# A change to a kernel

A Trainium2 kernel in raw Bass. Each change is traced through the code before it is run; then its result is given, and at the end why.

## The inputs

From the reference program:

~~~python
D_MODEL = 1024
BATCH = 1
SEQ = 512
DEPTH = 1
HEAD_DIM = 64
RWKV_HEADS = 8
RWKV_DIM = RWKV_HEADS * HEAD_DIM
LORA_W = 64
LORA_A = 64
LORA_G = 128
RWKV_COLS = 3 * RWKV_DIM + LORA_W + LORA_A + LORA_G
ATTN_PATTERNS = ((128, 1), (512, 4), (2048, 16))
ATTN_HEADS_PER_GROUP = 4
ATTN_HEADS = ATTN_HEADS_PER_GROUP * len(ATTN_PATTERNS)
ATTN_DIM = ATTN_HEADS * HEAD_DIM
ATTN_COLS = 3 * ATTN_DIM
ATTN_OUT_DIM = ATTN_HEADS_PER_GROUP * HEAD_DIM
ROT_DIM = HEAD_DIM // 4
ROPE_THETA = 500000.0
N_BRANCH = 2
IN_COLS = RWKV_COLS + ATTN_COLS + N_BRANCH * D_MODEL
MOE_GROUPS = 4
EXPERTS_PER_GROUP = 8
N_EXPERTS = MOE_GROUPS * EXPERTS_PER_GROUP
TOP_K_INNER = 2
D_EXPERT = D_MODEL // 2
MOE_BLOCK = 128
NORM_EPS = 1e-6
GN_EPS = 64e-5
DEPTH_2 = 2
CHUNK = 64
N_HEADS_A = 8
N_IDX_HEADS = 8
D_IDX = 64
TOPK_MAX = 256
Q_BLOCK = 128
N_HEADS_B = 8
N_PAST_CHUNKS = 8
BAND = (N_PAST_CHUNKS + 1) * CHUNK
REL_LO = -(CHUNK - 1)
REL_HI = 256
N_REL = REL_HI - REL_LO + 1
EPS = 1e-6
def setup_inputs(seed=0):
    out = dict(first_inputs(seed))
    for name, value in second_inputs(seed + 1).items():
        if name != "x":
            out[name + "_2"] = value
    return out
def setup_inputs(seed=0):
    import zlib
    import numpy as np
    out = dict(_drawn_inputs(seed))
    spreads = {}
    factors = {'gn_w': 2.832,
     'q_norm_g': 8.0,
     'k_norm_g': 8.0,
     'b_merge': 4.344,
     'b_router_group': 4.395,
     'b_router_expert': 3.527,
     'g_mix_2': 8.0,
     'b_in_2': 7.071,
     'qn_a_2': 8.0,
     'kn_a_2': 8.0,
     'qn_b_2': 8.0,
     'kn_b_2': 8.0,
     'rel_bias_2': 8.0,
     'g_ffn_2': 6.74}
    for name, (base, spread) in spreads.items():
        noise = np.random.default_rng([zlib.crc32(name.encode()), seed]).standard_normal(out[name].shape)
        drawn = base * np.exp(spread * noise) if base else spread * noise
        out[name] = jnp.asarray(drawn.astype(out[name].dtype))
    for name, factor in factors.items():
        out[name] = (out[name] * factor).astype(out[name].dtype)
    return out
~~~

## The kernel

This version passes the check below. Parts that the changes do not touch are left out, as marked.

~~~python
import itertools
from contextlib import ExitStack
import numpy as np
import concourse.bass as bass
from concourse import mybir
F32 = mybir.dt.float32
I32 = mybir.dt.int32
F32R = mybir.dt.float32r
BF16 = mybir.dt.bfloat16
ALU = mybir.AluOpType
ACT = mybir.ActivationFunctionType
AX = mybir.AxisListType.X
M, AD, SU, MX = ALU.mult, ALU.add, ALU.subtract, ALU.max
COPY, EXP, SIG, SQRT, SQUARE = ACT.Copy, ACT.Exp, ACT.Sigmoid, ACT.Sqrt, ACT.Square
NEG = -1e30
SENT = -3e38
# ... lines 17 to 37 left out
def constants():
# ... lines 39 to 66 left out
    near = np.abs(p - (np.arange(384)[None, :] - 128)) <= 64
# ... lines 68 to 76 left out
    def up(self, name, *label, by=1):
        self.counts[name] = self.counts.get(name, 0) + by
        if label:
            self.also(name, *label)
        return self.handle(name), by
# ... lines 82 to 84 left out
        assert label not in self.points, label
        self.points[label] = (name, self.counts.get(name, 0))
    def at(self, *label):
        if not self.known:
            return None, 0
        name, value = self.known[label]
        return self.handle(name), value
    def now(self, name):
        return self.handle(name), self.counts.get(name, 0)
# ... lines 94 to 104 left out
class Engine:
    def __init__(self, e):
        self.e, self.seen = e, {}
    def wait_ge(self, sem, value):
        if value > 0 and self.seen.get(id(sem), 0) < value:
            self.seen[id(sem)] = value
            self.e.wait_ge(sem, value)
    def branch(self, flag):
        return self.e.If(self.e.value_load(flag, min_val=0, max_val=1024) > 0)
    def matmul(self, *a, **k):
        return self.e.matmul(*a, **k)
    def transpose(self, *a, **k):
        return self.e.transpose(*a, **k)
    def activation(self, *a, **k):
        return self.e.activation(*a, **k)
    def tensor_tensor(self, *a, **k):
        return self.e.tensor_tensor(*a, **k)
# ... lines 122 to 131 left out
    def tensor_copy(self, *a, **k):
        return self.e.tensor_copy(*a, **k)
    def reciprocal(self, *a, **k):
        return self.e.reciprocal(*a, **k)
# ... lines 136 to 157 left out
HP = [slice(0, 64), slice(64, 128)]
NW, NH = 4, 3
BASE = 16512
AT_CON, AT_COLB, AT_SMALL, AT_X, AT_H, AT_RING, AT_HALF, AT_FREE, TOP = (0, 1808, 2096, 2816, 6912, 15104, 19200, 25344,
# ... lines 162 to 164 left out
def program(nc, T, out):
    ctx = ExitStack()
    marks = Marks(nc, ctx)
    up, landed, also, at, now = marks.up, marks.landed, marks.also, marks.at, marks.now
    psum = ctx.enter_context(nc.psum_tensor("psum", [128, 8, 512], F32))
    def bank(i):
        return psum[:, i, :]
    def sb(name, lo, *shape, dt=F32):
        n = int(np.prod(shape))
        words = n if dt is not BF16 else n // 2
        assert lo >= 0 and lo + words <= TOP, (name, lo, words)
        assert dt is not F32R or lo % 16 == 0, name
        t = nc.alloc_sbuf_tensor_at(name, [128, n], dt, offset=BASE + 4 * lo)
        return shaped(t[:, :], shape)
    class Area:
        def __init__(self, lo, hi=TOP):
            self.lo, self.hi = lo, hi
        def __call__(self, name, *shape, dt=F32):
            self.lo += -self.lo % (16 if dt is F32R else 8)
            a = sb(name, self.lo, *shape, dt=dt)
            n = int(np.prod(shape))
            self.lo += n if dt is not BF16 else n // 2
            assert self.lo <= self.hi, (name, self.lo, self.hi)
            return a
# ... lines 189 to 198 left out
    g8 = small("g8", 5)
# ... lines 200 to 204 left out
    def K(name, lo=0, hi=None):
        o, w = CONS[name]
        return con[:, o + lo:o + (w if hi is None else hi)]
    def col(name, i, n=1):
        return colb[:, COLS[name][0] + i:COLS[name][0] + i + n]
    ident, ist = K("ident"), K("ist")
# ... lines 211 to 232 left out
    LAST_WOVEN = len(tiles) - 1
# ... lines 234 to 241 left out
    for L in range(2):
# ... lines 243 to 268 left out
    US = rk("US", 14, 512)
# ... lines 270 to 280 left out
    U = sb("U", rk.lo, 14, 514)
# ... lines 282 to 299 left out
        SL.append(dict(lw=s[0], cum=s[1], a=s[2], e3=s[3], t1=s[4], Aa=s[5], Bb=s[6], Kt=s[7], An=s[8], e1=s[9],
                       MakT=s[0], Dm=s[1], Dt=s[2], Lt=s[3], R0=s[4], D2=s[5], Dt2=s[6], D4=s[7], R1=s[9],
                       QT=s[2], GT=s[6], H=s[1], KV=s[5]))
# ... lines 303 to 312 left out
    Y_BANK, ADA_BANK = 6, 7
    def piece(d, name):
        return G_[d][name] if name in OUTS else SL[d][name]
    oH = [sb(f"oH{n}", AT_FREE + n * 512, 512, dt=F32R) for n in range(2)]
    oL = [sb(f"oL{n}", AT_FREE + 1024 + n * 512, 512, dt=F32R) for n in range(2)]
# ... lines 318 to 326 stand in the diff
    glog = [sb(f"glog{i}", AT_FREE + 16384 + 2048 * i, 4, 512) for i in range(4)]
    mH, mL = sb("mH", AT_H, 8, 512, dt=F32R), sb("mL", AT_H + 4096, 8, 512, dt=F32R)
    mbuf = {"m1": (glog, sb("m1mF", AT_FREE + 16384 + 8192, 4, 512))}
    W_AT = (AT_FREE + 8192, AT_FREE + 12288, AT_FREE, AT_FREE + 4096, AT_RING, AT_HALF, AT_H + 4096, AT_FREE + 16384)
    wslot = [sb(f"wslot{i}", lo, 4096) for i, lo in enumerate(W_AT)]
    hT = sb("hT", AT_H, 8, 512)
    xn2 = sb("xn2", W_AT[7], 4, 1024)
    Sel = sb("Sel", W_AT[7] + 4096, 4, 32 * SLOTS, dt=BF16)
    ex = Area(W_AT[7] + 8192, TOP - 288)
# ... lines 336 to 350 left out
    YH, YL = [sb(f"Y{n}", AT_H + 2048 + 1024 * i, 1024, dt=F32R) for i, n in enumerate("HL")]
# ... lines 352 to 357 left out
    def turn_bank(j):
        return 7 if j else 6
# ... lines 360 to 365 left out
    b2.lo = AT_FREE + 8192
# ... lines 367 to 391 left out
    TURN_BANKS, OUT_BANKS, GATE_BANKS = (4, 5), (6, 7), (2, 3)
    class Attention:
# ... lines 394 to 411 left out
        def joint(self, u):
            return 2 * (self.span[u][1] - self.span[u][0]) <= 512
        def alone(self, u):
            return self.jobs[self.units[u][0]]["key"][0] == "b"
        def end(self, u):
            if 0 <= u < self.n and self.last(u) and self.jobs[self.units[u][0]]["end"]:
                return self.jobs[self.units[u][0]]
# ... lines 419 to 428 stand in the diff
    def values1(kind, hp, b, h, n):
        hd = 2 * hp + h
        if kind == "near":
            V, c = (Vrow, b + n if b == 0 else b - 1 + n) if b in (0, 3) else (Vmid, b - 1 + n)
            return V[:, c, hd * 64:hd * 64 + 64]
        return Vres[:, b, n * 256 + hd * 64:n * 256 + hd * 64 + 64]
    def attention1_order():
        turns = [0]
# ... lines 437 to 447 stand in the diff
            if t + 1 < N1:
                yield "score", t + 1
            if t < N1:
                yield "fill", t
                yield "exp", t
            if t in BETWEEN:
                yield BETWEEN[t]
            if 0 <= t - LAG1 < N1:
# ... lines 456 to 463 stand in the diff
            for tb in range(4):
                w = (tb + 1) * 128
                qs = slice(tb * 128, tb * 128 + 128)
                if kind == "a":
                    piece_ = (qaT[:, hp, qs], kaT[:, 0, 0:w], (sel[tb], sel[tb]), [[va[:, c, :] for c in range(tb + 1)]] * 2)
# ... lines 469 to 474 left out
                jobs.append(dict(pieces=[piece_], c=tb * 128, out=o, first=tb == 0, end=tb == 3, tb=tb, hp=hp,
                                 key=(kind, hp), acc=hp % 2))
    A2 = []
    for L in range(2):
# ... lines 479 to 485 left out
    TURNS = [("An", "Aa"), ("Bn", "Bb"), ("Kn", "Kt")]
# ... lines 487 to 489 left out
        for n, (tag, ci, ch) in enumerate(WOVEN):
# ... lines 491 to 496 left out
        who, ci, ch = WOVEN[n]
# ... lines 498 to 511 left out
        after = {(0, 0): [("tables",)],
                 (0, 1): [("U", 0), ("shift", 12), ("shift", 13)],
                 (1, 0): [("x",)],
                 (1, 1): [("lora", 0, 0, 0)],
                 (1, 2): [("lora", 0, 0, 1), ("early", 0, 0, "cum")],
                 (1, 3): [("U", 1), ("lora", 0, 1, 0), ("shift", 4), ("kk", 0, "squares")],
# ... lines 518 to 526 left out
        for ci, ch in enumerate(G_rkv):
# ... lines 528 to 530 left out
    def recurrence_order():
# ... lines 532 to 549 left out
        for pr in range(4):
# ... lines 551 to 582 left out
                    if pr < 3:
                        yield from more()
                if pr == 3 and s in (2, 4):
                    yield ("mods", "mods_out")[s // 2 - 1],
                yield from event(False)
# ... lines 588 to 594 stand in the diff
    HEADS = {"qi": (Zq, 8, 1), "ki": (ks[:, :, 128:192], 1, 0), "ka": (ks[:, :, 0:64], 1, 0), "qa": (vb, 8, 2),
             "qb": (Zq, 8, 3), "kb": (vb, 8, 4)}
    def head_steps(ci):
        norm = [("square", 0), ("square", 1), ("rsqrt",), ("scale", 0), ("scale", 1)]
        if ci == 1:
            return [("rope", "qi")] + [("turn", "qi", j) for j in range(4)]
        if ci == 0:
            return ([("index",), ("rope", "ki"), ("twice", "ki"), ("turn", "ki", 0)] + [(x[0], "ka", *x[1:]) for x in norm] +
# ... lines 603 to 606 left out
        if ci in (3, 4):
# ... lines 608 to 617 left out
        for ci, ch in enumerate(G_proj[L]):
# ... lines 619 to 645 left out
    def beside(L):
        steps, by_step = list(gate_steps(L)), {}
# ... lines 648 to 652 left out
    def tensor_program(pe):
        free = {b: [] for b in range(8)}
        def clear(b):
            for label in free[b]:
                pe.wait_ge(*at(*label))
        def x_of(k):
            return hH[:, k, :], hL[:, k, :]
        def gemm(tag, ci, ch, banks, stay, pair, ready=None):
            for ti in range(len(ch.tiles)):
                yield from gemm_tile(tag, ci, ch, ti, banks, stay, pair, ready)
        def gemm_tile(tag, ci, ch, ti, banks, stay, pair, ready=None):
# ... lines 664 to 669 left out
        def gemm_bank(tag, ci, ch, ti, j, banks, stay, pair, ready=None):
# ... lines 671 to 735 left out
        def turned(o, x):
# ... lines 737 to 775 left out
        def rw_prep(pr, d, i):
            b = CHAIN_BANKS[d][i % 2]
            if 5 <= i < 8:
                name, src = TURNS[i - 5]
# ... lines 780 to 814 left out
        def rw_loop(pr, d, s, part):
# ... lines 816 to 819 left out
            Y = bank(Y_BANK)
# ... lines 821 to 859 left out
        def rw_gated(pr):
# ... lines 861 to 868 left out
        def rw_turned(pr):
# ... lines 870 to 884 left out
        def attention(A):
# ... lines 886 to 894 left out
            def turn_p(u):
                n, (lo, hi) = A.units[u][0], A.span[u]
                for h in range(2):
# ... lines 898 to 904 left out
                    j.then_inc(*up("at_pe", A.tag, "t", u, h))
                    free[b] = [(A.tag, "pt", u, 0 if A.joint(u) else h)]
            def out(u):
# ... lines 908 to 921 left out
                m.then_inc(*up("at_pe", A.tag, "o", u))
                if A.end(u):
# ... lines 924 to 926 left out
                    pe.wait_ge(*at(A.tag, "inv", job["key"]))
# ... lines 928 to 932 left out
                    m.then_inc(*up("at_pe", A.tag, "sums", job["key"]))
# ... lines 934 to 945 left out
        def a1_score(u):
            kind, hp, b = UNITS1[u]
            banks = SCORE1[u % 2]
            for x in banks:
                clear(x)
# ... lines 951 to 962 stand in the diff
        def a1_turn1(u, b):
            clear(b)
            pe.wait_ge(*at("a1", "e", u, 1))
            for h in range(2):
                for n in range(2):
                    i = pe.transpose(bank(b)[:, 256 * h + 128 * n:256 * h + 128 * n + 128],
                                     S1[:, u % NS1, h, 128 * n:128 * n + 128], ident)
            i.then_inc(*up("at_pe", "a1", "t", u))
            free[b] = [("a1", "pt", u)]
        def a1_out(u):
            kind, hp, b = UNITS1[u]
            x = OUT_BANKS[hp]
            if b == 0:
                clear(x)
# ... lines 977 to 979 left out
            for n in range(2):
                for h in range(2):
                    i = pe.matmul(bank(x)[HP[h], keys1(kind, b)], values1(kind, hp, b, h, n),
                                  PT1[:, u % NP1, h, 128 * n:128 * n + 128], start=n == 0, stop=n == 1)
# ... lines 984 to 1007 stand in the diff
                run(gemm(tag, ("p", n), prod, (GEMM_BANKS, SIDE_BANKS)[n % 2], "weights", (Xa, Xb)[br],
                         (ready_a, ready_b)[br]))
            for n, ch in enumerate(wo):
                run(gemm(tag, ("w", n), ch, (GEMM_BANKS, SIDE_BANKS)[n], "tokens", lambda k: (mH[:, k, :], mL[:, k, :]),
                         lambda k: (tag, "mL", k)))
        def route():
            for b in range(4):
                clear(b)
# ... lines 1016 to 1165 left out
        def projection(L):
            tag, n_side = f"p{L}", 0
            ready = {"ki": "twice", "ka": "twice", "qi": "rope", "qa": "rope", "qb": "scale", "kb": "scale"}
            for step, *args in projection_order(L):
# ... lines 1170 to 1178 left out
                if step == "score":
# ... lines 1180 to 1191 left out
                    i.then_inc(*up("side_pe", tag, "score", tb, hp))
# ... lines 1193 to 1203 left out
        handlers = {"rkv": rkv_tile, "kk": rw_kk, "lora": rw_lora, "values": rw_values, "prep": rw_prep, "bonus": rw_bonus,
                    "loop": rw_loop, "gated": rw_gated, "turned": rw_turned, "gemm": rw_gemm,
                    "turn": a1_turn, "mods": lambda: modulation(0)}
        for step, *args in recurrence_order():
            if step in handlers:
# ... lines 1209 to 1215 stand in the diff
        merge("m1", lambda k: (yH[k], yL[k]), lambda k: (oH[k], oL[k]), lambda k: ("yL", k),
              lambda k: ("a1", "oL", ("g", k)))
        norm("n2", xn2)
        route()
        expert_in(0)
# ... lines 1221 to 1236 left out
        for L in range(2):
# ... lines 1238 to 1257 left out
    def scalar_program(ac):
        done = [0]
        def split_to(n, last=LAST_WOVEN):
            while done[0] <= min(n, last):
# ... lines 1262 to 1265 left out
                ac.activation(tile_view(halfH[half_of[m]], m), tile_view(ring[ring_of[m]], m),
                              COPY).then_inc(*up("split_act", "hsplit", m))
# ... lines 1268 to 1270 left out
        def norm(tag, xn, ht, scale, ready, first_tile, last):
# ... lines 1272 to 1285 left out
            if tag == "n2":
                for k in range(1, 8, 2):
                    ac.wait_ge(*at(tag, "turn", k))
                    ac.activation(hT[:, k, :], bank(SIDE_BANKS[k % 4]), COPY,
                                  scale=scale(k)).then_inc(*up("norm_act", tag, "ht", k))
# ... lines 1291 to 1325 left out
        def rw_early(pr, d, x):
# ... lines 1327 to 1331 left out
            if x == "cl":
                ac.wait_ge(*at("ev", pr, d, "cl"))
                ac.activation(s["lw"], s["lw"], EXP, scale=-DECAY).then_inc(*up(A, "ev", pr, d, "elw"))
        def rw_prep(pr, d, i):
            if 5 <= i < 8:
# ... lines 1337 to 1339 left out
                ac.activation(piece(d, name), bank(CHAIN_BANKS[d][i % 2]),
                              COPY).then_inc(*up(f"rw_act{d}", "ev", pr, d, name))
            elif i >= 14 and PRODS[i - 14][0] in BY_ACT:
                name = PRODS[i - 14][0]
                ac.wait_ge(*at("pe", pr, d, name))
                ac.activation(piece(d, name), bank(CHAIN_BANKS[d][i % 2]),
                              COPY).then_inc(*up(f"rw_act{d}", "ev", pr, d, name))
# ... lines 1347 to 1350 left out
        def rw_turned(pr):
            ac.wait_ge(*at("y_turned", pr))
            ac.activation(yH[pr], bank(CHAIN_BANKS[1][1]), COPY).then_inc(*up("rw_act", "yH", pr))
# ... lines 1354 to 1357 left out
        def rw_spill(n, j):
            tag, ci, ch = WOVEN[n]
            ac.wait_ge(*at(tag, ci, j))
            if tag in "qk":
# ... lines 1362 to 1366 left out
                ac.activation(Zst[:, j, 0:ch.w], b, COPY).then_inc(*up("ev_act", "a1", tag, ci, "z", j))
# ... lines 1368 to 1370 left out
            ac.activation(o, bank(GEMM_BANKS[j])[:, 0:ch.w], COPY).then_inc(*up("ev_act", tag, ci, "out", j))
            ac.wait_ge(*at(tag, ci, "out", j))
            keep(gate_rows[ci, j] if tag == "g" else v_rows[j * 128:(j + 1) * 128, 512 * ci:512 * ci + ch.w], o, tag, ci, j)
        def staged(w):
            m = spilled[0]
            if m > 1:
                ac.wait_ge(*at("spilled", m - 2))
            return stage[m % 2][:, 0:w]
        def keep(dst, o, *label):
            m = spilled[0]
            ac.dma_start(dst, o).then_inc(*landed(f"spill{m % 2}", "spilled", m))
            also(f"spill{m % 2}", "kept", *label)
            spilled[0] += 1
        def a1_ms(who, ci):
            ac.wait_ge(*at("a1", who, ci, "ms"))
# ... lines 1386 to 1398 stand in the diff
            ac.wait_ge(*at(*ready))
            if sq_free[t % 2]:
                ac.wait_ge(*at(*sq_free[t % 2]))
            ac.activation(sq[:, t % 2, 0:64 * H], Z[:, t, :], SQUARE).then_inc(*up("hd_act", tag, who, "sq", t))
            sq_free[t % 2] = (tag, who, "ss", t)
# ... lines 1404 to 1406 left out
        def turned_out(tag, who, j, b, OT, g):
# ... lines 1408 to 1410 left out
            ac.wait_ge(*at("g8"))
            if g is None:
                ac.activation(OT[:, j, :], bank(b), COPY).then_inc(*up("hd_act", tag, who, "o", j))
            else:
                ac.activation(OT[:, j, :], bank(b), COPY, scale=g).then_inc(*up("hd_act", tag, who, "o", j))
        def attention(A):
            for t in range(A.n + A.lag + 5):
                yield t
                if t < A.n and A.last(t):
                    n = A.units[t][0]
                    ac.wait_ge(*at(A.tag, "nm", n))
                    if n >= 8:
                        ac.wait_ge(*at(A.tag, "sums", A.jobs[n // 4 * 4 - 5]["key"]))
                    for h in range(2):
                        S = A.S[:, n % A.n_s, h, 0:A.width[n]]
                        ac.activation(S, S, EXP, bias=A.nm[:, n % A.n_s, h:h + 1],
                                      accum_out=A.l[:, n % 8, h:h + 1]).then_inc(*up("at_act", A.tag, "e", n, h))
                u = t - A.lag
                if 0 <= u < A.n:
# ... lines 1430 to 1432 left out
                    ac.wait_ge(*at(A.tag, "t", u, int(A.joint(u))))
                    if A.joint(u):
                        o = A.PT[:, u % A.n_p, :, 0:w]
                        src = bank(TURN_BANKS[u % 2])[:, 0:2 * w].rearrange("p (h x) -> p h x", h=2)
                    else:
                        o, src = A.PT[:, u % A.n_p, 0, 0:w], bank(TURN_BANKS[0])[:, 0:w]
                    ac.activation(o, src, COPY).then_inc(*up("at_act", A.tag, "pt", u, 0))
                    if not A.joint(u) and A.alone(u):
                        ac.wait_ge(*at(A.tag, "t", u, 1))
                        ac.activation(A.PT[:, u % A.n_p, 1, 0:w], bank(TURN_BANKS[1])[:, 0:w],
                                      COPY).then_inc(*up("at_act", A.tag, "pt", u, 1))
                job = A.end(u - 1)
                if job:
                    ac.wait_ge(*at(A.tag, "sums", job["key"]))
                    ac.activation(A.Lr, bank(TURN_BANKS[1]), COPY).then_inc(*up("at_act", A.tag, "Lr", job["key"]))
                job = A.end(u - 3)
                if job:
                    ac.wait_ge(*at(A.tag, "oF", job["key"]))
                    ac.activation(job["out"][0], A.oF, COPY).then_inc(*up("at_act", A.tag, "oH", job["key"]))
# ... lines 1452 to 1468 left out
        def experts():
# ... lines 1470 to 1473 left out
            for j in range(16):
# ... lines 1475 to 1486 left out
                for n in range(2):
# ... lines 1488 to 1490 left out
                    ac.activation(YH[:, n * 512:(n + 1) * 512], bank(2 + n), COPY,
                                  scale=gslot[:, j:j + 1]).then_inc(*up("moe_act", "YH", j, n))
# ... lines 1493 to 1548 left out
        def ffn(L):
            tag = f"f{L}"
            for part, (ups, nk, down) in enumerate(G_ffn[L]):
                for n, (c0, w, (gate, upw)) in enumerate(ups):
# ... lines 1553 to 1563 left out
                    for cb in range(nb):
# ... lines 1565 to 1567 left out
                        ac.activation(aH[:, d0 + cb, :], gs[:, cb, :],
                                      COPY).then_inc(*up("ev_act", tag, "aH", part, d0 + cb))
# ... lines 1570 to 1575 left out
        ac.activation(cact, col("c", 0, 8), SIG).then_inc(*up("ev_act", "c_sig"))
        def rkv_tile(ci, ti):
            split_to(G_rkv[ci].tiles[ti][0] + 2)
        def rkv_out(ci):
            for cb in range(G_rkv[ci].w // 128):
                j = G_rkv[ci].c0 // 128 + cb
                ac.wait_ge(*at("rkv", ci, cb))
                ac.activation(U[:, j, 1:513], bank(GEMM_BANKS[cb]), COPY).then_inc(*up("ev_act", "U", j))
# ... lines 1584 to 1590 left out
        handlers = {"rkv": rkv_tile, "U": rkv_out, "x": x_ready, "tables": tables, "kk": rw_kk, "lora": rw_lora, "values": rw_values, "early": rw_early, "prep": rw_prep,
                    "turned": rw_turned, "gemm": rw_gemm, "spill": rw_spill, "ms": a1_ms, "turn": a1_turn,
                    "norming": rw_norming}
        for step, *args in recurrence_order():
            if step in handlers:
                handlers[step](*args)
        def a1_exp(u):
            ac.wait_ge(*at("a1", "nm", u))
            for h in range(2):
                ac.activation(S1[:, u % NS1, h, :], S1[:, u % NS1, h, :], EXP, bias=nm1[:, u, h:h + 1],
                              accum_out=l1[:, u, h:h + 1]).then_inc(*up("at_act", "a1", "e", u, h))
        def a1_turn1(u, b):
            if u >= NP1:
                ac.wait_ge(*at("a1", "o", u - NP1))
# ... lines 1605 to 1624 stand in the diff
            if (step, *args) == ("step", N1 + 2):
                split_to(LAST_WOVEN + 1, FIRST_OF_SECOND - 1)
        merge("m1", lambda n: col("bm", n), FIRST_OF_SECOND - 1)
        norm("n2", xn2, None, lambda k: col("norm2", k), lambda t: ("m1", ("w", 1), "out", t), None, None)
        experts()
        experts_for_all()
        for L in range(2):
            norm(f"n3{L}", n3_xn, n3_ht, None, lambda t, L=L: ("f0", "x", 1, 1, t) if L else ("added", 15, 2 * t + 1),
# ... lines 1633 to 1642 left out
    def vector_program(ve):
        done, beside_ffn = [0], [None]
        def split_to(n, last=LAST_WOVEN):
            while done[0] <= min(n, last):
                m = done[0]
                ve.wait_ge(*at("hsplit", m))
                ve.tensor_tensor(tile_view(halfL[half_of[m]], m), tile_view(ring[ring_of[m]], m),
                                 tile_view(halfH[half_of[m]], m).bitcast(F32), SU).then_inc(*up("split_dve", "lsplit", m))
# ... lines 1651 to 1655 left out
        def norm(tag, xn, ht, scale, shift, first_tile, last):
            D = "norm_dve"
            for lo, hi, ts in ((0, 3, (0, 1)), (3, 4, (3,))):
                ve.wait_ge(*at(tag, "root", lo))
                ve.reciprocal(n_rs[:, lo:hi], n_rs[:, lo:hi]).then_inc(*up(D, tag, "rs", lo))
# ... lines 1661 to 1869 left out
        def rw_norming(pr, i):
            Y, t3 = US[:, pr, :], US[:, 4 + pr, :]
# ... lines 1872 to 1888 left out
                ve.tensor_tensor(tc, by_chunk(Vn[pr % 2]), repeat_cols(bon, 64), M).then_inc(*up(R_, "t3", pr))
# ... lines 1890 to 1900 left out
        def rw_gated(pr):
# ... lines 1902 to 1904 left out
        def rw_turned(pr):
# ... lines 1906 to 1920 left out
            ve.tensor_scalar(z_ss[:, :, 0:H], z_ss[:, :, 0:H], 1.0 / 64, EPS, M, AD).then_inc(*up(H_, "a1", who, ci, "ms"))
# ... lines 1922 to 1966 left out
        def rope(tag, who, Z, H, tmp, half=None):
# ... lines 1968 to 1982 left out
        def turned_out(tag, who, j, b, OT, g):
# ... lines 1984 to 2092 left out
            ve.tensor_copy(sums16[:, 0, :], K("before")).then_inc(*up(O_))
# ... lines 2094 to 2187 left out
        def expert_in(j):
            for half in range(2):
                ks_ = slice(4 * half, 4 * half + 4)
# ... lines 2191 to 2200 left out
        def added(j, x):
# ... lines 2202 to 2206 left out
            ve.tensor_tensor(xs, xs, bank(rows_bank(j, x)), AD).then_inc(*up(O_, "added", j, x))
# ... lines 2208 to 2377 left out
        def ffn(L):
            tag, D = f"f{L}", "ev_dve"
            beside_ffn[0] = None if L else modulation(1)
            for part, (ups, nk, down) in enumerate(G_ffn[L]):
                for n, (c0, w, (gate, upw)) in enumerate(ups):
# ... lines 2383 to 2395 left out
                    for cb in range(nb):
                        ve.wait_ge(*at(tag, "aH", part, d0 + cb))
                        ve.tensor_tensor(aL[:, d0 + cb, :], gs[:, cb, :], aH[:, d0 + cb, :].bitcast(F32),
                                         SU).then_inc(*up(D, tag, "aL", part, d0 + cb))
# ... lines 2400 to 2411 left out
        ve.tensor_scalar(omka, col("ka", 0, 4), -1.0, 1.0, M, AD).then_inc(*up(R_))
        ve.tensor_tensor(om, col("mup", 0, 14), col("mun", 0, 14), AD).then_inc(*up(R_))
# ... lines 2414 to 2417 left out
        ve.tensor_tensor(cact, cact, col("c", 0, 8), M).then_inc(*up("ada_dve", "cact"))
        def rkv_tile(ci, ti):
            split_to(G_rkv[ci].tiles[ti][0] + 2)
        def tables():
            rope_tables("t1")
            for n, g in enumerate([col("gqk", 0)] + [col(f"gab{L}", g) for L in range(2) for g in (0, 2)]):
                ve.tensor_scalar(g8[:, n:n + 1], g, 0.125, None, M).then_inc(*up("hd_dve", *(("g8",) * (n == 4))))
        handlers = {"rkv": rkv_tile, "tables": tables, "shift": shifted, "kk": rw_kk, "early": rw_early, "begin": rw_begin, "prep": rw_prep, "bonus": rw_bonus,
                    "loop": rw_loop, "norming": rw_norming, "gated": rw_gated, "turned": rw_turned, "ada": rw_ada, "mods_out": rw_mods_out,
                    "gemm": rw_gemm, "sum": a1_sum, "ms": a1_ms, "scale": a1_scale, "gain": a1_gain, "rope": a1_rope_}
        for step, *args in recurrence_order():
            if step in handlers:
                handlers[step](*args)
        ve.wait_ge(*at("toe_in"))
        D1 = "at_dve"
        def a1_fill(u):
            kind, hp, b = UNITS1[u]
# ... lines 2435 to 2480 stand in the diff
            if (step, *args) == ("step", N1 + 2):
                split_to(LAST_WOVEN + 1, FIRST_OF_SECOND - 1)
        merge("m1", FIRST_OF_SECOND - 1)
        norm("n2", xn2, None, lambda k: col("norm2", k), None, None, None)
        route()
        experts()
        for L in range(2):
# ... lines 2488 to 2508 left out
    def pool_program(po):
# ... lines 2510 to 2514 left out
        for h in range(2):
            for buf, src in ((gnw, "gnw"), (gnb, "gnb")):
                row = T[src][h:h + 1, :].to_broadcast([64, 256]).rearrange("p (a b) -> p a b", a=4)
                po.dma_start(buf[HP[h], :, :], row).then_inc(*landed("lora"))
# ... lines 2519 to 2521 left out
        for who, src in (("q", "q_norm_g"), ("k", "k_norm_g")):
            po.dma_start(z_g[who], T[src][:, 0:16].to_broadcast([128, 16])).then_inc(*landed("gqk"))
# ... lines 2524 to 2535 left out
        for ci in range(2):
# ... lines 2537 to 2569 left out
        for L in range(2):
# ... lines 2571 to 2575 left out
            for ci, ch in enumerate(G_proj[L]):
# ... lines 2577 to 2579 left out
                for c0, w in ([(512, 128), (1152, 72)] if ci == 0 else [(ch.c0, 512)]):
                    po.dma_start(brow[ci % 2][:, lo:lo + w],
                                 T["b_in_2"][L:L + 1, c0:c0 + w].to_broadcast([128, w])).then_inc(*landed(f"brow{ci % 2}"))
# ... lines 2583 to 2586 left out
            for h in range(8):
                if h >= 4:
                    po.wait_ge(*at(f"a2{L}", "fill", 4 * (h // 2 - 2) + 3, h % 2))
# ... lines 2590 to 2601 left out
            po.wait_ge(*at(f"a2{L}", "oL", ("a", 3)))
            po.wait_ge(*at("mod_out", L))
            for n in range(2):
                po.dma_start(gts[n], mod_rows[L, n:n + 1, :].to_broadcast([128, 1024])).then_inc(*landed(f"gt{n}", "gt_in", L, n))
            for n in range(48 * (L == 0)):
                modulation(1, n)
    def sync_program(sp):
        def load(n):
            w, nk, pieces = tiles[n]
            r = ring_of[n]
            if ring_before[n] is not None:
                sp.wait_ge(*at("lsplit", ring_before[n]))
            for src, o in pieces:
                dst = tile_view(ring[r], n)[:, :, o:o + src.shape[-1]]
                sp.dma_start(dst, src.rearrange("(k p) n -> p k n", p=128)).then_inc(*landed(f"ring{r}"))
            also(f"ring{r}", "tile_in", n)
        def expert_tile(i):
            j, part, h = i // 6, i % 6 // 2, i % 2
            src = T[("w_gate", "w_up", "w_down")[part]][0, 2 * j + h]
            nk = (8, 8, 4)[part]
            if i >= 8:
                jb, pb = (i - 8) // 6, (i - 8) % 6 // 2
                sp.wait_ge(*(at("gu", jb, pb) if pb < 2 else at("y", jb, 1)))
            elif i == 7:
                sp.wait_ge(*at("rows"))
                sp.wait_ge(*at("n2", "turn", 7))
            sp.dma_start(wslot[i % 8].rearrange("p (k n) -> p k n", k=nk),
                         src.rearrange("(p k) n -> p k n", p=128)).then_inc(*landed(f"wslot{i % 8}", "expert_in", i))
        for t in (0, 2):
            sp.dma_start(X[:, t, :], T["x"][0, t * 128:(t + 1) * 128, :]).then_inc(*landed(f"x{t}", "x_in", t))
# ... lines 2632 to 2645 stand in the diff
                for i in range(2):
                    expert_tile(i)
        sp.wait_ge(*at("m1", ("p", 3), 3))
        for i in range(2, 4):
            expert_tile(i)
        sp.wait_ge(*at("tile", FIRST_OF_SECOND - 1))
        for i in range(4, 7):
            expert_tile(i)
        for t in range(4):
            sp.wait_ge(*at("n2", "xn", t))
            sp.dma_start(rows[t * 128:(t + 1) * 128, :], xn2[:, t, :]).then_inc(*landed("rows"))
# ... lines 2657 to 2659 left out
        sp.wait_ge(*at("gu", 15, 1))
        for n in range(FIRST_OF_SECOND, FIRST_OF_SECOND + NW):
            load(n)
        sp.wait_ge(*at("flag"))
        known = dict(sp.seen)
        with sp.branch(flag[0:1, 0:1]):
            sp.wait_ge(*at("y", 15, 1))
            for x in range(32):
                for n, name in enumerate(("w_gate", "w_up", "w_down")):
                    if x:
                        sp.wait_ge(*(at("f_gu", 4 * x - 1, 1) if n < 2 else at("f_y", 8 * x - 1)))
# ... lines 2671 to 2674 left out
            sp.wait_ge(*at("f_x", 255))
        sp.seen = known
        for n in range(FIRST_OF_SECOND + NW, len(tiles)):
            load(n)
        for tb in range(4):
            sp.wait_ge(*at("f1", "x", 1, 1, tb))
            sp.dma_start(out[0, tb * 128:(tb + 1) * 128, :], X[:, tb, :]).then_inc(*landed("out", "out", tb))
        sp.wait_ge(*at("out", 3))
# ... lines 2683 to 2707 left out
def kernel(**inputs):
# ... lines 2709 to 2715 left out
    for L in range(2):
# ... lines 2717 to 2743 left out
    T = {k: nc.dram_tensor(f"in_{k}", x.shape, mybir.dt.from_np(x.dtype), kind="ExternalInput").ap()
# ... lines 2745 to 2749 left out
~~~

## The check

Each version is built for the chip and then run in the instruction-level simulator with its race detector on. The run must end, and the outputs must be finite and agree with the reference within bounds. A version can fail by a data race, a semaphore race, a deadlock, NaN or inf, wrong values, a read of memory that it has not written, or a refusal by the build. The simulator fills memory that was never written with NaN and refuses most reads of bytes that still belong to an earlier tile.

## Change 1, to the kernel above

~~~diff
--- before.py
+++ after.py
@@ -318,9 +318,7 @@
     v_rows = nc.dram_tensor("v_rows", [512, 768], F32).ap()
     qk_rows = nc.dram_tensor("qk_rows", [2, 6, 128, 512], F32).ap()
     gate_rows = nc.dram_tensor("gate_rows", [4, 4, 128, 512], F32).ap()
-    a1 = Area(AT_RING)
-    qT, kT = a1("qT", 6, 512), a1("kT", 6, 512)
-    a1p = Area(a1.lo, AT_FREE)
+    qT, kT = sb("qT", AT_HALF + 2048, 6, 512), sb("kT", AT_H + 5120, 6, 512)
     toe = sb("toe", AT_H, 640)
     Vrow, Vmid, Vres = sb("Vrow", AT_H + 1024, 4, 256), sb("Vmid", AT_H + 2048, 3, 256), sb("Vres", AT_H + 3072, 4, 512)
     a1s = Area(AT_LATE)
@@ -419,10 +417,12 @@
     UNITS1 = [(kind, hp, b) for kind in ("near", "far") for hp in range(2) for b in range(4)]
     N1, LAG1, NS1, NP1 = 16, 2, 4, 3
     KEYS1, MASK1 = (0, 64, 192, 256), (128, 64, 64, 0)
-    S1, PT1 = a1s("a1S", NS1, 2, 256), a1p("a1PT", NP1, 2, 256)
-    mx1, nm1, l1, mp1 = a1s("a1mx", N1, 2), a1s("a1nm", N1, 2), a1s("a1l", N1, 2), a1s("a1mp", 2, 4, 2)
-    MA1, LA1, OA1, EA1 = ([a1s(f"a1{n}{hp}", 512) for hp in range(2)] for n in ("MA", "LA", "OA", "EA"))
+    S1, PT1 = a1s("a1S", NS1, 2, 256), a1s("a1PT", NP1, 2, 256)
+    mx1, nm1, l1, was1 = a1s("a1mx", N1, 2), a1s("a1nm", N1, 2), a1s("a1l", N1, 2), a1s("a1was", 2, 4, 4)
+    fA1, fB1 = a1s("a1fA", 2, 4, 2), a1s("a1fB", 2, 4, 2)
+    J1, OA1, FB1 = ([a1s(f"a1{n}{hp}", 512) for hp in range(2)] for n in ("J", "OA", "FB"))
     oF1 = a1s("a1oF", 512)
+    assert a1s.lo <= AT_FREE + 16384
     SCORE1 = ((0, 1), (2, 3))
     def keys1(kind, b):
         return slice(128 * b, 128 * b + 128) if kind == "near" else slice(b, 512, 4)
@@ -437,11 +437,16 @@
         def turn_bank():
             turns[0] += 1
             return TURN_BANKS[turns[0] % 2]
-        special = {4: [("spread", "M", "near", 0)], 5: [("permute", 0)], 6: [("spread", "L", "near", 0)],
-                   7: [("keep", 0)], 8: [("spread", "M", "near", 1)], 9: [("permute", 1)],
-                   10: [("spread", "L", "near", 1)], 11: [("keep", 1)], 13: [("spread", "M", "far", 0)],
-                   14: [("spread", "L", "far", 0)], 15: [("finish", 0)], 17: [("spread", "M", "far", 1)],
-                   18: [("spread", "L", "far", 1)], 19: [("finish", 1)]}
+        special = {}
+        for hp in range(2):
+            steps = ((4, "joint"), (5, "joint_out"), (6, "permute"), (7, "permute_out"), (7, "keep"), (12, "factors"),
+                     (14 - hp, "spread", "FB"), (15 - hp, "spread_out", "FB"), (15 - 2 * hp, "spread", "FA"),
+                     (16 - 2 * hp, "spread_out", "FA"), (16 - hp, "finish"))
+            for late, step, *what in steps:
+                special.setdefault(4 * hp + late, []).append((step, hp, *what))
+        for steps in special.values():
+            steps.sort(key=lambda x: x[1])
+        banks = {}
         yield "score", 0
         for t in range(20):
             yield "step", t
@@ -456,8 +461,10 @@
                 yield "turn1", t - LAG1, turn_bank()
             if 0 <= t - LAG1 - 1 < N1:
                 yield "out1", t - LAG1 - 1
-            for x in special.get(t, []):
-                yield (*x, turn_bank()) if x[0] in ("spread", "permute") else x
+            for step, *which in special.get(t, []):
+                if step in ("joint", "permute", "spread"):
+                    banks[step, *which] = turn_bank(),
+                yield step, *which, *banks.get((step.removesuffix("_out"), *which), ())
     jobs = []
     for kind in ("b", "a"):
         for hp in range(4):
@@ -588,7 +595,8 @@
             for x in early:
                 yield x
         assert not events and not sums
-    BETWEEN = {**{1 + i: ("norming", 3, i) for i in range(9)}, 11: ("gated", 3), 12: ("turned", 3)}
+    BETWEEN = {**{1 + i: ("norming", 3, i) for i in range(9)}, 11: ("gated", 3), 12: ("gated_out", 3), 13: ("turned", 3),
+               14: ("turned_out", 3)}
     def chunk_at(d, s):
         c = s if d == 0 else 7 - s
         return c, slice(c * 64, c * 64 + 64)
@@ -951,12 +959,13 @@
             if kind == "near":
                 ks_ = slice(KEYS1[b], KEYS1[b] + 256)
                 for h, x in enumerate(banks):
-                    i = pe.matmul(bank(x)[:, 0:256], qT[HP[h], hp, keys1(kind, b)], kT[HP[h], hp, ks_], start=True, stop=True)
+                    i = pe.matmul(bank(x)[:, 0:256], qT[HP[h], hp, 128 * b:128 * b + 128], kT[HP[h], hp, ks_], start=True,
+                                  stop=True)
             else:
                 for n in range(2):
                     for h, x in enumerate(banks):
-                        i = pe.matmul(bank(x)[:, 128 * n:128 * n + 128], qT[HP[h], 2 + 2 * n + hp, keys1(kind, b)],
-                                      kT[HP[h], 2 + 2 * n + hp, keys1(kind, b)], start=True, stop=True)
+                        i = pe.matmul(bank(x)[:, 128 * n:128 * n + 128], qT[HP[h], 2 + 2 * n + hp, 128 * b:128 * b + 128],
+                                      kT[HP[h], 2 + 2 * n + hp, 128 * b:128 * b + 128], start=True, stop=True)
             i.then_inc(*up("at_pe", "a1", "s", u))
             for h, x in enumerate(banks):
                 free[x] = [("a1", "fill", u, h)]
@@ -984,24 +993,32 @@
             i.then_inc(*up("at_pe", "a1", "o", u))
             if b == 3:
                 free[x] = [("a1", "OA", hp)] if kind == "near" else [("a1", "added", hp)]
-        def a1_spread(what, kind, hp, b):
+        def a1_joint(hp, b):
             clear(b)
-            src = {"M": mx1, "L": l1}[what]
-            u0 = UNITS1.index((kind, hp, 0))
-            pe.wait_ge(*(at("a1", "fill", u0 + 3, 1) if what == "M" else at("a1", "e", u0 + 3, 1)))
+            pe.wait_ge(*at("a1", "e", 4 * hp + 3, 1))
             for x in range(4):
                 for h in range(2):
-                    i = pe.matmul(bank(b)[HP[h], keys1(kind, x)], src[:, u0 + x, h:h + 1].to_broadcast([128, 64]), ident,
-                                  start=True, stop=True)
-            i.then_inc(*up("at_pe", "a1", "spread", what, kind, hp))
-            free[b] = [("a1", what, kind, hp)]
+                    for n, src in enumerate((mx1, l1)):
+                        i = pe.matmul(bank(b)[64 * h + 32 * n:64 * h + 32 * n + 32, x * 128:x * 128 + 128],
+                                      src[:, 4 * hp + x, h:h + 1].to_broadcast([128, 32]), ident, start=True, stop=True)
+            i.then_inc(*up("at_pe", "a1", "joint", hp))
+            free[b] = [("a1", "J", hp)]
         def a1_permute(hp, b):
             clear(b)
-            pe.wait_ge(*at("a1", "M", "near", hp))
+            pe.wait_ge(*at("a1", "J", hp))
             for r in range(4):
-                i = pe.transpose(bank(b)[:, r * 128:r * 128 + 128], MA1[hp][:, r:512:4], ident)
+                i = pe.transpose(bank(b)[:, r * 128:r * 128 + 128], J1[hp][:, r:512:4], ident)
             i.then_inc(*up("at_pe", "a1", "permute", hp))
-            free[b] = [("a1", "mp", hp)]
+            free[b] = [("a1", "was", hp)]
+        def a1_spread(hp, what, b):
+            clear(b)
+            pe.wait_ge(*at("a1", "factors", hp))
+            for r in range(4):
+                for h in range(2):
+                    i = pe.matmul(bank(b)[HP[h], r:512:4], {"FA": fA1, "FB": fB1}[what][:, hp, r, h:h + 1].to_broadcast([128, 64]),
+                                  ident, start=True, stop=True)
+            i.then_inc(*up("at_pe", "a1", "spread", what, hp))
+            free[b] = [("a1", what, hp)]
         def merge(tag, Xa, Xb, ready_a, ready_b):
             plan, wo = merges[tag]
             for n, (half, _, br, prod) in enumerate(plan):
@@ -1209,7 +1226,8 @@
                 handlers[step](*args)
         for who in ("q", "k"):
             pe.wait_ge(*at("qk_in", who))
-        handlers |= {"score": a1_score, "turn1": a1_turn1, "out1": a1_out, "spread": a1_spread, "permute": a1_permute}
+        handlers |= {"score": a1_score, "turn1": a1_turn1, "out1": a1_out, "joint": a1_joint, "permute": a1_permute,
+                     "spread": a1_spread}
         for step, *args in attention1_order():
             if step in handlers:
                 handlers[step](*args)
@@ -1386,13 +1404,16 @@
             H = 8 - 4 * ci
             ac.activation(z_ss[:, :, 0:H], z_ss[:, :, 0:H], SQRT).then_inc(*up("hd_act", "a1", who, ci, "root"))
         def a1_turn(who, ci, j):
-            o = staged(512)
+            o = staged_at = staged(512)
             ac.wait_ge(*at(("a1", who, ci), "turn", j))
             ac.wait_ge(*at("g8"))
-            ac.activation(o, bank(Y_BANK), COPY, scale=g8[:, 0:1] if who == "q" else col("gqk", 1)
+            src = bank(Y_BANK)
+            if 4 * ci + j >= 2:
+                o, src = o.rearrange("p (r i) -> p r i", r=4), src.rearrange("p (i r) -> p r i", r=4)
+            ac.activation(o, src, COPY, scale=g8[:, 0:1] if who == "q" else col("gqk", 1)
                           ).then_inc(*up("hd_act", "a1", who, ci, "o", j))
             ac.wait_ge(*at("a1", who, ci, "o", j))
-            keep(qk_rows["qk".index(who), 4 * ci + j], o, who, ci, j)
+            keep(qk_rows["qk".index(who), 4 * ci + j], staged_at, who, ci, j)
             turned_last[0] = (("a1", who, ci), "turn", j)
         sq_free = [None, None]
         def square(tag, who, Z, H, sq, t, ready):
@@ -1605,20 +1626,25 @@
             ac.wait_ge(*at("a1", "t", u))
             ac.activation(PT1[:, u % NP1, :, :].rearrange("p h x -> p (h x)"), bank(b),
                           COPY).then_inc(*up("at_act", "a1", "pt", u))
-        def a1_spread(what, kind, hp, b):
-            if kind == "near":
-                ac.wait_ge(*at("a1", "spread", what, kind, hp))
-                ac.activation({"M": MA1, "L": LA1}[what][hp], bank(b), COPY).then_inc(*up("at_act", "a1", what, kind, hp))
-            elif what == "L":
-                ac.wait_ge(*at("a1", "M", kind, hp))
-                ac.activation(EA1[hp], EA1[hp], EXP).then_inc(*up("at_act", "a1", "EA", hp))
+        def a1_joint_out(hp, b):
+            ac.wait_ge(*at("a1", "joint", hp))
+            ac.activation(J1[hp], bank(b), COPY).then_inc(*up("at_act", "a1", "J", hp))
+        def a1_factors(hp):
+            ac.wait_ge(*at("a1", "less", hp))
+            ac.activation(fA1[:, hp, :, :], fA1[:, hp, :, :], EXP).then_inc(*up("at_act", "a1", "shrink", hp))
+        def a1_spread_out(hp, what, b):
+            if what == "FB":
+                ac.wait_ge(*at("a1", "spread", "FB", hp))
+                ac.activation(FB1[hp], bank(b), COPY).then_inc(*up("at_act", "a1", "FB", hp))
         def a1_keep(hp):
             ac.wait_ge(*at("a1", "o", 4 * hp + 3))
             ac.activation(OA1[hp], bank(OUT_BANKS[hp]), COPY).then_inc(*up("at_act", "a1", "OA", hp))
         def a1_finish(hp):
             ac.wait_ge(*at("a1", "oF", hp))
             ac.activation(oH[hp], oF1, COPY).then_inc(*up("at_act", "a1", "oH", ("g", hp)))
-        handlers |= {"exp": a1_exp, "turn1": a1_turn1, "spread": a1_spread, "keep": a1_keep, "finish": a1_finish}
+        del handlers["turned"]
+        handlers |= {"exp": a1_exp, "turn1": a1_turn1, "joint_out": a1_joint_out, "factors": a1_factors,
+                     "spread_out": a1_spread_out, "keep": a1_keep, "finish": a1_finish, "turned_out": rw_turned}
         for step, *args in attention1_order():
             if step in handlers:
                 handlers[step](*args)
@@ -2435,46 +2461,49 @@
             if u >= NS1:
                 ve.wait_ge(*at("a1", "t", u - NS1))
             if kind == "far":
-                ve.wait_ge(*at("a1", "mp", hp))
+                ve.wait_ge(*at("a1", "was", hp))
             ve.wait_ge(*at("a1", "s", u))
             for h in range(2):
                 ve.tensor_tensor_reduce(out=S1[:, u % NS1, h, :], in0=bank(SCORE1[u % 2][h])[:, 0:256],
                                         in1=toe[:, MASK1[b]:MASK1[b] + 256] if kind == "near" else toe[:, 384:640],
-                                        scale=1.0, scalar=SENT if kind == "near" else mp1[:, hp, b, h:h + 1], op0=AD,
+                                        scale=1.0, scalar=SENT if kind == "near" else was1[:, hp, b, 2 * h:2 * h + 1], op0=AD,
                                         op1=MX, accum_out=mx1[:, u, h:h + 1]).then_inc(*up(D1, "a1", "fill", u, h))
             ve.wait_ge(*at("a1", "fill", u, 1))
             ve.tensor_scalar(nm1[:, u, :], mx1[:, u, :], -1.0, None, M).then_inc(*up(D1, "a1", "nm", u))
-        def a1_permute(hp, b):
+        def a1_permute_out(hp, b):
             ve.wait_ge(*at("a1", "permute", hp))
-            ve.tensor_copy(mp1[:, hp, :, :], bank(b).rearrange("p (r c) -> p r c", r=4)[:, :, 0:128:64]
-                           ).then_inc(*up(D1, "a1", "mp", hp))
-        def a1_spread(what, kind, hp, b):
-            if kind == "near":
-                return
-            ve.wait_ge(*at("a1", "spread", what, kind, hp))
-            if what == "M":
-                ve.tensor_tensor(EA1[hp], MA1[hp], bank(b), SU).then_inc(*up(D1, "a1", what, kind, hp))
-                return
-            ve.wait_ge(*at("a1", "L", "near", hp))
-            ve.wait_ge(*at("a1", "EA", hp))
-            ve.tensor_tensor(LA1[hp], LA1[hp], EA1[hp], M).then_inc(*up(D1))
+            ve.tensor_copy(was1[:, hp, :, :], bank(b).rearrange("p (r c) -> p r c", r=4)[:, :, 0:128:32]
+                           ).then_inc(*up(D1, "a1", "was", hp))
+        def a1_factors(hp):
+            u0 = 8 + 4 * hp
+            A, B = fA1[:, hp, :, :], fB1[:, hp, :, :]
             ve.wait_ge(*now(D1))
-            ve.tensor_tensor(LA1[hp], LA1[hp], bank(b), AD).then_inc(*up(D1, "a1", what, kind, hp))
-            ve.wait_ge(*at("a1", "OA", hp))
-            ve.tensor_tensor(OA1[hp], OA1[hp], EA1[hp], M).then_inc(*up(D1))
+            ve.tensor_tensor(A, was1[:, hp, :, 0:4:2], mx1[:, u0:u0 + 4, :], SU).then_inc(*up(D1, "a1", "less", hp))
+            ve.wait_ge(*at("a1", "shrink", hp))
+            ve.tensor_tensor(B, A, was1[:, hp, :, 1:4:2], M).then_inc(*up(D1))
             ve.wait_ge(*now(D1))
-            ve.reciprocal(LA1[hp], LA1[hp]).then_inc(*up(D1))
+            ve.wait_ge(*at("a1", "e", u0 + 3, 1))
+            ve.tensor_tensor(B, B, l1[:, u0:u0 + 4, :], AD).then_inc(*up(D1))
+            ve.wait_ge(*now(D1))
+            ve.reciprocal(B, B).then_inc(*up(D1))
+            ve.wait_ge(*now(D1))
+            ve.tensor_tensor(A, A, B, M).then_inc(*up(D1, "a1", "factors", hp))
+        def a1_spread_out(hp, what, b):
+            if what == "FA":
+                ve.wait_ge(*at("a1", "spread", "FA", hp))
+                ve.wait_ge(*at("a1", "OA", hp))
+                ve.tensor_tensor(OA1[hp], OA1[hp], bank(b), M).then_inc(*up(D1, "a1", "FA", hp))
         def a1_finish(hp):
             ve.wait_ge(*at("a1", "o", 8 + 4 * hp + 3))
+            ve.wait_ge(*at("a1", "FB", hp))
+            ve.tensor_tensor(FB1[hp], FB1[hp], bank(OUT_BANKS[hp]), M).then_inc(*up(D1, "a1", "added", hp))
             ve.wait_ge(*now(D1))
-            ve.tensor_tensor(OA1[hp], OA1[hp], bank(OUT_BANKS[hp]), AD).then_inc(*up(D1, "a1", "added", hp))
-            ve.wait_ge(*now(D1))
-            if hp:
-                ve.wait_ge(*at("a1", "oL", ("g", 0)))
-            ve.tensor_tensor(oF1, OA1[hp], LA1[hp], M).then_inc(*up(D1, "a1", "oF", hp))
+            ve.tensor_tensor(oF1, OA1[hp], FB1[hp], AD).then_inc(*up(D1, "a1", "oF", hp))
             ve.wait_ge(*at("a1", "oH", ("g", hp)))
             ve.tensor_tensor(oL[hp], oF1, oH[hp].bitcast(F32), SU).then_inc(*up(D1, "a1", "oL", ("g", hp)))
-        handlers |= {"fill": a1_fill, "permute": a1_permute, "spread": a1_spread, "finish": a1_finish}
+        del handlers["gated"], handlers["turned"]
+        handlers |= {"fill": a1_fill, "permute_out": a1_permute_out, "factors": a1_factors, "spread_out": a1_spread_out,
+                     "finish": a1_finish, "gated_out": rw_gated, "turned_out": rw_turned}
         for step, *args in attention1_order():
             if step in handlers:
                 handlers[step](*args)
@@ -2632,14 +2661,14 @@
         for n in range(LAST_WOVEN + 1):
             load(n)
         sp.wait_ge(*at("tile", LAST_WOVEN))
-        sp.wait_ge(*at("t3", 2))
         for who, (n, o) in {"q": (0, qT), "k": (1, kT)}.items():
             for ci in range(2):
                 for j in range(4 - 2 * ci):
                     sp.wait_ge(*at("kept", who, ci, j))
             sp.dma_start(o, qk_rows[n].rearrange("j p t -> p j t")).then_inc(*landed(f"qk_{who}", "qk_in", who))
-        sp.wait_ge(*at("a1", "s", N1 - 1))
         for n in range(LAST_WOVEN + 1, FIRST_OF_SECOND):
+            if n == LAST_WOVEN + NW:
+                sp.wait_ge(*at("t3", 2))
             load(n)
             if n == LAST_WOVEN + NW:
                 sp.wait_ge(*at("a1", "oL", ("g", 1)))
~~~

### Trace

1. The hunks in order, without judgement.
 - SBUF: `qT` moves to AT_HALF+2048, `kT` to AT_H+5120. `PT1` moves into `a1s`, `mp1` becomes `was1` [2,4,4], `fA1`/`fB1` are new, and J, OA, FB replace MA, LA, OA, EA. An assert bounds `a1s`.
 - `special`: joint, joint_out, permute, permute_out, keep, factors, spread, spread_out, finish, on banks 4/5. `BETWEEN` splits gated and turned.
 - PE: score slices, joint, permute, spread.
 - ACT: `a1_turn` regroups columns; new outs and factors.
 - DVE: the softmax merge moves to token-on-partition form.
 - SP: the wait `t3, 2` moves and the wait on score 15 goes.

2. Addresses in words. AT_H=6912, AT_RING=15104, AT_HALF=19200, AT_FREE=25344. `qT` is 21248 to 24320, inside the half area. `kT` is 12032 to 15104, ending exactly at AT_RING. `Vres` ends at 6912+3072+2048=12032, so it only touches `kT`. Could the two loads overwrite live `hH`/`hL` or half tiles? `sp.wait_ge(*at("tile", LAST_WOVEN))` precedes both loads, so the woven matmuls have finished. The "kept" waits cover the DRAM source. PE waits `qk_in` for both. The layout of Vn, which `t3` protects, is left out. Neither the first load nor the ring tiles can be checked against it.

3. Ring and half reuse. Tiles after LAST_WOVEN now load during attention; `qT` and `kT` no longer lie in the ring. The only split inside attention is at `("step", N1 + 2)`, t=18. Both splitting engines have by then passed exp 15 or fill 15, which follow score 15, so overwriting `qT` is ordered. `mL` overlaps `kT`, but `merge` comes after attention.

4. `a1s` grows: 2048+1536+3072+512 against 2048+4096+512 for the large tiles, about 0.5K words more. AT_LATE is left out, so no total can be formed; the new assert stops at AT_FREE+16384, where `glog` starts. What recurrence state still lies above AT_LATE is not printed.

5. Column regrouping. For row index 4ci+j of 2 or more, the ACT output is `(r i)` and the source `(i r)`, so column 128r+i holds token 4i+r. Far scores use rows 2+2n+hp, which are 2 to 5, with slice 128b: the same tokens as the former `b:512:4`. Near rows 0 and 1 stay natural, and `keys1("near")` equals 128b. The output of `a1_out` still goes to `keys1`. `staged_at` is the flat view given to the DMA. Agrees.

6. Joint. Each matmul has K=128, 32 stationary columns and N=128, so its output is [32,128] at partitions 0, 32, 64 or 96. The Trainium skill's TensorE page permits those column tiles. Do the start flags destroy anything? Nothing accumulates, and clearing bits keeps data, as the PSUM page says. `e(4hp+3, 1)` follows each `nm` and `fill`, so `mx1` and `l1` are ready. The permute transposes tokens 4i+r; columns 0, 32, 64, 96 give max h0, sum h0, max h1, sum h1. `2 * h` picks the max, `1:4:2` the sums.

7. Turn-bank draws, counting from 1 (odd gives 5, even 4):
 - t4: turn 2 on 5, joint 0 on 4; t5: turn 3 on 5; t6: turn 4 on 4, permute 0 on 5; t7: turn 5 on 4; t8: turn 6 on 5, joint 1 on 4; t9: turn 7 on 5; t10: turn 8 on 4, permute 1 on 5; t11: turn 9 on 4; t12: turn 10 on 5; t13: turn 11 on 4.
 - t14: turn 12 on 5, FB0 on 4; t15: turn 13 on 5, FA0 on 4; t16: turn 14 on 5; t17: turn 15 on 4, FB1 on 5, FA1 on 4.
 Does PE need a bank whose reader stands behind a later PE instruction? Joint 0 is read at t5, before the need at t6; permute 0 at t7, before t8; joint 1 at t9, before t10; permute 1 at t11, before t12. FB0 is read at t15, where ACT first passes turn 13, already issued before FA0. FA0 is read at t16, before t17. FB1 and FA1 use different banks and are read at t18. No cycle.

8. Factors. hp=0 at t12: fills 8 to 11 are issued by t11 and `now(D1)` covers them. ACT's "shrink" follows "less"; DVE then waits for it. `e(11,1)` guards `l1`. Every later dependent DVE pair has `now(D1)`. For hp=1 at t16 units 12 to 15 are filled by t15. The was-waits: fill 8 at t8 needs permute_out at t7, fill 12 at t12 needs t11. Mathematically A=exp(old−new), B=A·l_near+l_far, then B=1/B and A=A/B. Both maxima are finite, and since `was1` seeds the far maximum, exp(old−new) is at most 1.

9. Spread and finish. `bank(b)[HP[h], r:512:4]` returns the factor for partition i to token 4i+r. FB is copied by ACT, and FA multiplies `OA1` after `keep`. Finish hp0 at t16 waits for `o` 11, issued at t14, and FB0 from t15; `now(D1)` covers FA and the product. For hp1 the removed wait on `oL` is replaced: `now(D1)` includes `oL 0`, and DVE itself waited for `oH 0` before it. `oF1` is not overwritten early. The far output bank is released by "added", after its read.

10. The split of gated and turned. PE turned at t13 writes CHAIN_BANKS[1][1]; ACT reads it at t14. If that bank were 4, turn 11 at t13 would wait on ACT, which itself waits for turn 11 first: a deadlock. If it is 5, turn 12 at t14 comes after the read and is safe; banks 0 to 3 also close, since ACT at t14 needs only score 14, issued before turned. The value is left out. Gated is read by DVE at t12, which needs only score 12, issued at t11 before gated. The deletes come after the recurrence loop, so earlier handlers survive.

11. SP order: tile LAST_WOVEN+4 waits `t3, 2`, which does not depend on that tile; the split at t18 needs only tile LAST_WOVEN+1. No cycle through the printed lines.

12. Weighing. No printed line yields a fault. The riskiest new access is the `kT` load over `hL`, closed by `at("tile", LAST_WOVEN)`. The remaining risks are the unseen chain bank and unseen recurrence buffers under the moved tiles. A pass is the forecast.

Verdict before the run: it passes the check (chance of passing: 76 in 100).

### Result

The version passed the check.

## Why change 1 passed

A near version deadlocked:

~~~text
DeadlockException: Deadlock detected!
simulate(): machine quiescent with 62 timeline(s) still parked — deadlock:
  core 0 I-21939: parked on SemWait { wait: SyncWait { sync_type: semaphore, id: 133, ant_name: Some("at_act"), wait_mode: sem_ge_imm, wait_value: Some(52), wait_reg: None }, receive_overhead_ns: 7 }
  core 0 I-27649: parked on SemWait { wait: SyncWait { sync_type: semaphore, id: 107, ant_name: Some("at_pe"), wait_mode: sem_ge_imm, wait_value: Some(48), wait_reg: None }, receive_overhead_ns: 8 }
[cut]
~~~

From that version to this one:

~~~diff
--- before.py
+++ after.py
@@ -440,7 +440,9 @@
         special = {}
         for hp in range(2):
-            for late, step in ((4, "joint"), (5, "joint_out"), (6, "permute"), (7, "permute_out"), (7, "keep"), (12, "factors"),
-                               (14 - hp, "spread"), (15 - hp, "spread_out"), (16 - hp, "finish")):
-                special.setdefault(4 * hp + late, []).append((step, hp))
+            steps = ((4, "joint"), (5, "joint_out"), (6, "permute"), (7, "permute_out"), (7, "keep"), (12, "factors"),
+                     (14 - hp, "spread", "FB"), (15 - hp, "spread_out", "FB"), (15 - 2 * hp, "spread", "FA"),
+                     (16 - 2 * hp, "spread_out", "FA"), (16 - hp, "finish"))
+            for late, step, *what in steps:
+                special.setdefault(4 * hp + late, []).append((step, hp, *what))
         for steps in special.values():
             steps.sort(key=lambda x: x[1])
@@ -460,10 +462,8 @@
             if 0 <= t - LAG1 - 1 < N1:
                 yield "out1", t - LAG1 - 1
-            for step, hp in special.get(t, []):
-                if step in ("joint", "permute"):
-                    banks[step, hp] = turn_bank(),
-                if step == "spread":
-                    banks[step, hp] = turn_bank(), turn_bank()
-                yield step, hp, *banks.get((step.removesuffix("_out"), hp), ())
+            for step, *which in special.get(t, []):
+                if step in ("joint", "permute", "spread"):
+                    banks[step, *which] = turn_bank(),
+                yield step, *which, *banks.get((step.removesuffix("_out"), *which), ())
     jobs = []
     for kind in ("b", "a"):
@@ -1011,14 +1011,13 @@
             i.then_inc(*up("at_pe", "a1", "permute", hp))
             free[b] = [("a1", "was", hp)]
-        def a1_spread(hp, *banks):
-            for f, b, label in zip((fB1, fA1), banks, ("FB", "FA")):
-                clear(b)
-                pe.wait_ge(*at("a1", "factors", hp))
-                for r in range(4):
-                    for h in range(2):
-                        i = pe.matmul(bank(b)[HP[h], r:512:4], f[:, hp, r, h:h + 1].to_broadcast([128, 64]), ident,
-                                      start=True, stop=True)
-                i.then_inc(*up("at_pe", "a1", "spread", label, hp))
-                free[b] = [("a1", label, hp)]
+        def a1_spread(hp, what, b):
+            clear(b)
+            pe.wait_ge(*at("a1", "factors", hp))
+            for r in range(4):
+                for h in range(2):
+                    i = pe.matmul(bank(b)[HP[h], r:512:4], {"FA": fA1, "FB": fB1}[what][:, hp, r, h:h + 1].to_broadcast([128, 64]),
+                                  ident, start=True, stop=True)
+            i.then_inc(*up("at_pe", "a1", "spread", what, hp))
+            free[b] = [("a1", what, hp)]
         def merge(tag, Xa, Xb, ready_a, ready_b):
             plan, wo = merges[tag]
@@ -1634,7 +1633,8 @@
             ac.wait_ge(*at("a1", "less", hp))
             ac.activation(fA1[:, hp, :, :], fA1[:, hp, :, :], EXP).then_inc(*up("at_act", "a1", "shrink", hp))
-        def a1_spread_out(hp, *banks):
-            ac.wait_ge(*at("a1", "spread", "FB", hp))
-            ac.activation(FB1[hp], bank(banks[0]), COPY).then_inc(*up("at_act", "a1", "FB", hp))
+        def a1_spread_out(hp, what, b):
+            if what == "FB":
+                ac.wait_ge(*at("a1", "spread", "FB", hp))
+                ac.activation(FB1[hp], bank(b), COPY).then_inc(*up("at_act", "a1", "FB", hp))
         def a1_keep(hp):
             ac.wait_ge(*at("a1", "o", 4 * hp + 3))
@@ -2489,8 +2489,9 @@
             ve.wait_ge(*now(D1))
             ve.tensor_tensor(A, A, B, M).then_inc(*up(D1, "a1", "factors", hp))
-        def a1_spread_out(hp, *banks):
-            ve.wait_ge(*at("a1", "spread", "FA", hp))
-            ve.wait_ge(*at("a1", "OA", hp))
-            ve.tensor_tensor(OA1[hp], OA1[hp], bank(banks[1]), M).then_inc(*up(D1, "a1", "FA", hp))
+        def a1_spread_out(hp, what, b):
+            if what == "FA":
+                ve.wait_ge(*at("a1", "spread", "FA", hp))
+                ve.wait_ge(*at("a1", "OA", hp))
+                ve.tensor_tensor(OA1[hp], OA1[hp], bank(b), M).then_inc(*up(D1, "a1", "FA", hp))
         def a1_finish(hp):
             ve.wait_ge(*at("a1", "o", 8 + 4 * hp + 3))
~~~

The easiest place to break is the spread of the near and far factors through the two turn banks, 4 and 5.

In the near version both spreads of pair 0 were issued at t=14, after turn 12 on bank 5: FB on 4, FA on 5. Turn 13 at t=15 then drew bank 4, and its `clear(b)` waited for `("a1", "FB", 0)`. The scalar engine issues that copy only in `spread_out` at t=15, after its wait for `("a1", "t", 13)`. Each waited for the other.

The counts fit the message. Before turn 13, `at_pe` holds 16 scores, 13 turns, 12 outs, 2 joints, 2 permutes and 2 spreads, 47 in all, so turn 13 is 48. `at_act` before FB holds 32 exps, 14 `pt`, 2 J, 2 OA and 1 shrink, 51, so FB is 52. Those are the two parked waits.

`(15 - 2 * hp, "spread", "FA")` with one `turn_bank()` per spread prevents this. FB0 is on 4, turn 13 on 5, and FA0 on 4 follows turn 13 in the queue. Pair 1 may issue both at t=17, since turn 15 is the last turn.

The rule comes from the code: on in-order queues, a bank's release must not stand behind a wait on a later user of that bank.

On a chip. No chip run of this version is shown, and a pass in the simulator leaves that open.

The trace in hindsight. Step 7 decided it: "ACT first passes turn 13, already issued before FA0" is the order that the near version lacked, and its bank list recounts correctly.

Step 10 has two false phrases. DVE "needs only score 12": fill 12 also waits for `("a1", "t", 8)` and `("a1", "was", 1)`; turn 8 and permute 1 are both issued at t=10. ACT "needs only score 14": exp 14 waits for `nm`, whose fill 14 also waits for `("a1", "t", 10)`, issued at t=12, and the scalar engine must first pass its t=13 wait for `("a1", "t", 11)`, which is issued after `turned` but on bank 4. The conclusions stand.

Steps 2, 4 and 10 rested on left-out lines: the buffer under `t3`, AT_LATE, and `CHAIN_BANKS[1][1]`. The pass settles these for the simulated run; by step 10's argument that bank is not 4.

To carry over. When a change adds users to a rotating pair of PSUM banks, list every draw in issue order and check that each bank's release can be reached on the reading engine without waiting for the bank's next user.
